# A change to a kernel

A Trainium2 kernel in raw Bass. Each change is traced through the code before it is run; then its result is given, and at the end why.

## The inputs

From the reference program:

~~~python
D_MODEL = 1024
BATCH = 1
SEQ = 256
DEPTH = 2
ATT_HEADS = 4
D_ATT = D_MODEL // 2
ATT_DV = D_ATT // ATT_HEADS
ATT_DK = ATT_DV // 2
CC_CH = D_MODEL // 4
CC_GROUPS = 4
CC_K = 31
SC_CH = D_MODEL // 4
SC_K = 3
D_MIX = D_ATT + CC_CH + SC_CH
Q_COLS = ATT_HEADS * 2 * ATT_DK
K_COLS = ATT_HEADS * 2 * ATT_DK
V_COLS = ATT_HEADS * ATT_DV
CC_COLS = 2 * CC_CH
SC_COLS = 3 * SC_CH
D_IN = Q_COLS + K_COLS + V_COLS + CC_COLS + SC_COLS
D_FF = ((8 * D_MODEL // 3 + 255) // 256) * 256
MEM_LEN = 256
XA_HEADS = 4
XA_HD = D_MODEL // XA_HEADS
Q_BLOCK = 128
EPS = 1e-6
kernel_name = "hymba_style_diffattn_conformer_shortconv_hybrid"
_drawn_inputs = setup_inputs
def setup_inputs(seed: int = 0) -> dict:
    key = jax.random.key(seed)
    ks = iter(jax.random.split(key, 40))
    def nrm(shape, scale):
        return jax.random.normal(next(ks), shape, jnp.float32) * scale
    def gain(shape):
        return 1.0 + nrm(shape, 0.02)
    L, D, F = DEPTH, D_MODEL, D_FF
    return {
        "x": nrm((BATCH, SEQ, D), 1.0),
        "mem": nrm((BATCH, MEM_LEN, D), 1.0),
        "ffn1_norm": gain((L, D)),
        "ffn1_w_gate": nrm((L, D, F), D ** -0.5),
        "ffn1_w_up": nrm((L, D, F), D ** -0.5),
        "ffn1_w_down": nrm((L, F, D), F ** -0.5),
        "mix_norm": gain((L, D)),
        "w_in": nrm((L, D, D_IN), D ** -0.5),
        "lam_q1": nrm((L, ATT_DK), 0.1),
        "lam_k1": nrm((L, ATT_DK), 0.1),
        "lam_q2": nrm((L, ATT_DK), 0.1),
        "lam_k2": nrm((L, ATT_DK), 0.1),
        "diff_subln": gain((L, ATT_DV)),
        "cc_dw": nrm((L, CC_K, CC_CH), CC_K ** -0.5),
        "cc_dw_b": nrm((L, CC_CH), 0.01),
        "cc_ln_g": gain((L, CC_CH)),
        "cc_ln_b": nrm((L, CC_CH), 0.01),
        "sc_dw": nrm((L, SC_K, SC_CH), SC_K ** -0.5),
        "w_out": nrm((L, D_MIX, D), D_MIX ** -0.5),
        "xa_norm": gain((L, D)),
        "mem_norm": gain((L, D)),
        "xa_wq": nrm((L, D, XA_HEADS * XA_HD), D ** -0.5),
        "xa_wkv": nrm((L, D, 2 * XA_HEADS * XA_HD), D ** -0.5),
        "xa_wo": nrm((L, XA_HEADS * XA_HD, D), D ** -0.5),
        "ffn2_norm": gain((L, D)),
        "ffn2_w_gate": nrm((L, D, F), D ** -0.5),
        "ffn2_w_up": nrm((L, D, F), D ** -0.5),
        "ffn2_w_down": nrm((L, F, D), F ** -0.5),
        "final_norm": gain((D,)),
    }
def setup_inputs(seed=0):
    import zlib
    import numpy as np
    out = dict(_drawn_inputs(seed))
    spreads = {}
    factors = {'ffn1_norm': 3.739,
     'lam_q1': 3.103,
     'lam_k2': 2.801,
     'diff_subln': 4.854,
     'cc_dw_b': 7.347,
     'cc_ln_g': 6.607,
     'cc_ln_b': 8.0,
     'xa_norm': 8.0,
     'mem_norm': 8.0,
     'ffn2_norm': 6.05,
     'final_norm': 2.745}
    for name, (base, spread) in spreads.items():
        noise = np.random.default_rng([zlib.crc32(name.encode()), seed]).standard_normal(out[name].shape)
        drawn = base * np.exp(spread * noise) if base else spread * noise
        out[name] = __import__('jax').numpy.asarray(drawn.astype(out[name].dtype))
    for name, factor in factors.items():
        out[name] = (out[name] * factor).astype(out[name].dtype)
    return out
~~~

## The kernel

This version passes the check below. Parts that the changes do not touch are left out, as marked.

~~~python
from contextlib import ExitStack
import concourse.bass as bass
from concourse import mybir
F32 = mybir.dt.float32
F32R = mybir.dt.float32r
BF16 = mybir.dt.bfloat16
ALU = mybir.AluOpType
ACT = mybir.ActivationFunctionType
AX_X = mybir.AxisListType.X
P = 128
EPS = 1e-6
NORMS = ("ffn1_norm", "mix_norm", "xa_norm", "ffn2_norm", "mem_norm")
D, T, L, F = 1024, 256, 2, 2816
HEADS, DK, DV = 4, 64, 128
CC, KC, KS = 256, 31, 3
XH, XD = 4, 256
KD = D // P
TT = T // P
N = 512
CF = P
STEPS = F // CF
LAST = STEPS - 1
BLOCK = 2048
RING = 3 * BLOCK
# ... lines 25 to 31 stand in the diff
FFN_BLOCKS = 3 * STEPS
MIDDLE = 11 + 8 + 4 + 4 + 4
NB = 2 * FFN_BLOCKS + MIDDLE
# ... lines 35 to 43 left out
def late_parts(l, f, c):
    if (l, f) != (0, 0) or c not in (2, 3):
        return ((0, 8),)
    return ((0, 2), (2, 4), (4, 8)) if c == 2 else ((0, 4), (4, 8))
def layer_blocks(l):
    def ffn(f):
        stage = f"ffn{f + 1}"
        for ks, c in head_order(4 * l + 3 * f):
# ... lines 52 to 62 left out
    for stage, n in (("in", NIN), ("kv", NKV), ("out", NOUT), ("q", NQ), ("o", NO)):
# ... lines 64 to 67 left out
INDEX = {name: i for i, (name, width) in enumerate(RING_BLOCKS)}
def ring_places():
    place, before, at = [], [], 0
    for i, (_, w) in enumerate(RING_BLOCKS):
        at = 0 if at + w > RING else at
# ... lines 73 to 78 left out
LINE = 64
SHIFT = 16
GROUP = 1024
# ... lines 82 to 87 stand in the diff
    for i, (name, w) in enumerate(RING_BLOCKS):
        place.append(PLACE[i] + LINE * (PLACE[i] // GROUP) + (SHIFT if lo_is_stationary(name) else 0))
        for j in range(i):
# ... lines 91 to 116 left out
class Signals:
    def __init__(self, sem, events):
        self.sem, self.order, self.n, self.next = sem, {e: i for i, e in enumerate(events)}, len(events), 0
# ... lines 120 to 126 left out
def hymba_kernel(nc, x_d, mem_d, memT_d, w_d, par_d, const_d, fin_d, out_d):
    ctx = ExitStack()
    with ctx:
        def sb(name, shape, dt=F32):
            return ctx.enter_context(nc.sbuf_tensor(name, shape, dt))
        def sem(name):
            return ctx.enter_context(nc.semaphore(name))
        def overlay(first, second):
            with nc.sbuf_tensor(*first) as early:
                pass
            return early, ctx.enter_context(nc.sbuf_tensor(*second))
# ... lines 138 to 144 left out
        def activations(at):
            both = a_room[:, at:at + 2 * KD * T].rearrange("p (k a t) -> p k a t", k=KD, a=2)
            return both, both[:, :, 0, :], both[:, :, 1, :]
        a, a_hi, a_lo = activations(0)
        b, b_hi, b_lo = activations(OFF)
        hT_room = sb("hT", [P, 2 * SLOTS_H * T + TURN], F32R)
        def hidden_places(at):
            both = hT_room[:, at:at + 2 * SLOTS_H * T].rearrange("p (a s t) -> p a s t", a=2, s=SLOTS_H)
# ... lines 153 to 159 stand in the diff
        const = sb("const", [P, NCONST])
        ident = const[:, K_ID:K_ID + P]
        mean_w = const[:, K_MEAN:K_MEAN + P]
# ... lines 163 to 176 left out
        zqk, vx_lo = overlay(("zqk", [P, 2, TT, N], F32), ("vx_lo", [P, TT, D], F32R))
        qk_hi = sb("qk_hi", [P, 2 * HEADS, T], F32R)
        mean_r = sb("mean_r", [P, P], F32R)
# ... lines 180 to 185 stand in the diff
        diag_hi, diag_lo = hT_hi[:, SLOTS_H - 1, :], hT_lo[:, SLOTS_H - 1, :]
        rinv_bc = scratch[:, 7 * T:8 * T]
        v_sb = sb("v_sb", [P, TT, N])
        u_sb = sb("u_sb", [P, TT, CC])
        gbc = sb("gbc", [P, TT, N])
        gch = sb("gch", [P, TT, CC])
        sig = sb("sig", [P, TT, CC])
# ... lines 193 to 242 left out
        GG = ctx.enter_context(nc.psum_tensor("G", [P, 4, N], F32))
        G = [GG[:, i, :] for i in range(4)]
        DD = ctx.enter_context(nc.psum_tensor("D", [P, 4, N], F32))
        DB = [DD[:, i, :] for i in range(4)]
# ... lines 247 to 260 left out
        s_blk = sem("block_multiplied")
# ... lines 262 to 271 left out
        s_ahi = sem("a_hi_ready")
        s_alo = sem("a_lo_ready")
        s_ssq = sem("ssq_ready")
        s_first = sem("first_tile_squares_ready")
        s_rinv = sem("rinv_ready")
# ... lines 277 to 282 stand in the diff
        s_xcopy = sem("x_copied_from_psum")
        s_twice = sem("twice_identity_made")
        s_gu = sem("gate_up_scaled")
# ... lines 286 to 329 left out
        ENDS = ((0, 0, N), (0, N, D), (1, 0, N), (1, N, D))
        def gu_end(l, f, c):
            ks = head_parts(4 * l + 3 * f)[-1] if c < 2 else late_parts(l, f, c)[-1]
            return INDEX[l, f"ffn{f + 1}", ("gu", c) + ks] + 1
        def chunk(l, f, c):
            return 2 * STEPS * l + STEPS * f + c + 1
        def gain(norm, k):
            c = C_GAIN + 8 * NORMS.index(norm) + k
            return par[:, c:c + 1]
        def col(c):
            return par[:, c:c + 1]
        def tok(t):
            return slice(t * P, (t + 1) * P)
# ... lines 343 to 349 stand in the diff
        def channels(d):
            return DB[d // 2][:, d % 2 * T:(d % 2 + 1) * T]
        STORED = ((0, 0, N), (0, N, D), (1, 0, N), (1, N, D))
        def x_columns(p):
            return slice(P * X_PARTS[p][0], P * X_PARTS[p][1])
        def x_landed(p):
            return 32 if p == 0 else 16
        def load_first_x(engine, t):
            engine.dma_start(x_rows[:, t, x_columns(0)], x_d[tok(t), x_columns(0)]).then_inc(s_x[0], 16)
# ... lines 359 to 364 left out
        def pair(bank):
            return bank[:, :].rearrange("p (k t) -> p k t", k=2)
# ... lines 367 to 376 left out
        def _(sp):
# ... lines 378 to 416 left out
            def load_par(l):
                if l:
                    sp.wait_ge(s_alo, 32 * l)
# ... lines 420 to 425 left out
            for i, ((l, stage, n), _) in enumerate(RING_BLOCKS):
# ... lines 427 to 435 left out
                if (l, stage, n) == (0, "ffn1", ("down", 4)):
                    sp.wait_ge(s_xT, KD)
# ... lines 438 to 446 left out
            for i in (0, 1, 3):
                t, lo, hi = STORED[i]
                sp.wait_ge(s_fin[i], 1)
                sp.dma_start(out_d[tok(t), lo:hi], y[:, t, lo:hi]).then_inc(s_out, 16)
            sp.wait_ge(s_out, 2 * 16 * TT)
        @block.gpsimd
        def _(pool):
            def rsqrt(out, mean_sq, v, n):
                nc.gpsimd.tensor_tensor(v, mean_sq, eps[:, 0:n], ALU.add)
                pool.drain()
                return nc.gpsimd.tensor_tensor(out, v, half[:, 0:n], ALU.pow)
            nc.gpsimd.memset(ident, 1.0)
            pool.drain()
# ... lines 460 to 470 left out
            pool.drain()
            def norm(l, phase):
                pool.wait_ge(s_ssq, l * 4 + phase + 1)
                if (l, phase) == (0, 0):
                    pool.wait_ge(s_first, 2)
                    nc.gpsimd.tensor_tensor(mean_sq[:, :], ssq[:, 0, :], ssq[:, 1, :], ALU.add)
                    pool.drain()
                rsqrt(rinv[:, :], mean_sq[:, :], var[:, :], TT).then_inc(s_rinv, 1)
            for l in range(L):
                norm(l, 0)
                pool.drain()
                if l == 0:
                    pool.wait_ge(s_ssm, 1)
                    rsqrt(rmem[:, :], ssm[:, :], var[:, :], TT).then_inc(s_rmem, 1)
                    pool.drain()
                norm(l, 1)
                pool.drain()
                nc.gpsimd.tensor_tensor(rms[:, :], var[:, :], root[:, :], ALU.pow)
                nc.gpsimd.tensor_tensor(qscale[:, :], rinv[:, :], per_root[:, :], ALU.mult)
                pool.drain()
# ... lines 491 to 494 left out
                for t in range(TT):
# ... lines 496 to 498 left out
                    pool.drain()
# ... lines 500 to 504 left out
        def _(act):
            A = nc.scalar.activation
            def split_block(i):
                if BEFORE[i]:
                    act.wait_ge(s_blk, BEFORE[i])
                act.wait_ge(w_in[i % LOADS], landed(i))
                A(w_hi[:, part(i)], w_raw[:, part(i)], ACT.Copy).then_inc(s_hi, 1)
            def split(l, stage, n):
                split_block(INDEX[l, stage, n] if stage[:3] == "ffn" else INDEX[l, stage, 0] + n)
            def first_hi_part(ks):
                for k in ks:
# ... lines 516 to 522 stand in the diff
                    act.wait_ge(s_xup, 4 * (q - 1) + j + 1)
                    for k in (2 * j, 2 * j + 1):
                        A(to[:, k, :], x[:, k, :], ACT.Copy, scale=gain(NORMS[q % 4], k)).then_inc(s_ahi, 1)
                def squares(j):
                    A(squared[j // 2][:, j % 2, :], x[:, 2 * j:2 * j + 2, :].rearrange("p k t -> p (k t)"), ACT.Square,
                      scale=D ** -0.5).then_inc(s_sq, 1)
# ... lines 529 to 534 left out
                squares(2)
                squares(3)
# ... lines 537 to 544 stand in the diff
                def part_of(p, c):
                    split(0, "ffn1", ("gu", c) + parts[p])
                def second_tile_squares(n):
                    act.drain()
                    for p in ((0, 1, 2), (3, 4))[n]:
                        act.wait_ge(s_x[p], x_landed(p))
                    return A(junk[:, 0:N], x_rows[:, 1, n * N:(n + 1) * N], ACT.Square, scale=D ** -0.5,
# ... lines 552 to 567 left out
                part_of(4, 1)
                second_tile_squares(1).then_inc(s_ssq, 1)
# ... lines 570 to 580 stand in the diff
            def hidden_hi(l, f, c):
                act.wait_ge(s_h, chunk(l, f, c))
# ... lines 583 to 589 stand in the diff
                A(m_hi[:, k, :], m_raw[:, k, :], ACT.Copy, scale=gain("mem_norm", k)).then_inc(s_mhi, 1)
            def memory_squares(t):
                act.drain()
                act.wait_ge(s_mem, 16)
                last = A(junk[:, :], vx[:, t, :], ACT.Square, scale=D ** -0.5, accum_out=ssm[:, t:t + 1])
                if t == TT - 1:
                    last.then_inc(s_ssm, 1)
            def ffn(l, f):
# ... lines 598 to 600 left out
                else:
                    norm_start(4 * l + 3 * f)
# ... lines 603 to 612 stand in the diff
                        split(l, stage, ("last",))
                    nexts = after_ffn(l, f) if c == LAST else []
# ... lines 615 to 617 left out
                    if c % 2 and c < STEPS - 2:
                        split(l, stage, ("down", c - 1))
                    hidden_hi(l, f, c)
                    if c % 2 and c < STEPS - 2:
                        split(l, stage, ("down", c))
# ... lines 623 to 629 stand in the diff
                        memory_squares(c - 15)
            def mixer(l):
                def q_hi(ch):
                    act.wait_ge(s_blk, INDEX[l, "in", 0] + 8 + ch)
                    A(qk_hi[:, 2 * ch:2 * ch + 2, :], Q_BANKS[ch][:, :, 0:T], ACT.Copy
# ... lines 635 to 640 left out
                act.wait_ge(s_blk, INDEX[l, "in", 0] + 4)
# ... lines 642 to 648 left out
                if l == 0:
                    act.wait_ge(s_mbc, 1)
                    A(rmem_bc[:, :], DB[3][:, 0:T], ACT.Copy, scale=float(CC)).then_inc(s_mrbc, 1)
                split(l, "in", 7)
                act.wait_ge(s_blk, INDEX[l, "in", 0] + 6)
# ... lines 654 to 665 left out
                act.drain()
# ... lines 667 to 673 left out
                act.wait_ge(s_blk, INDEX[l, "in", 0] + 11)
# ... lines 675 to 683 left out
                act.wait_ge(s_blk, INDEX[l, "in", 0] + 13)
# ... lines 685 to 712 left out
                def k_hi(i):
                    act.wait_ge(s_blk, INDEX[l, "kv", 0] + i + 1)
                    A(kx_hi[:, 2 * i:2 * i + 2, :], K_BANKS[i % 2][:, :, 0:T], ACT.Copy
                      ).then_inc(att_act.sem, att_act.one(f"kv{i}"))
                def v_hi(ch):
                    act.wait_ge(s_blk, INDEX[l, "kv", 0] + 2 * ch + 2)
                    for b in range(2):
                        last = A(vx_hi[:, b, (ch - 2) * N:(ch - 1) * N], kv_banks(ch)[b][:, :], ACT.Copy,
                                 scale=rmem[:, b:b + 1])
# ... lines 722 to 732 left out
                act.drain()
# ... lines 734 to 765 left out
                def o_hi(t):
                    act.wait_ge(att_pe.sem, att_pe.at(l, f"oT{t}"))
                    A(b_hi[:, A_ATT:, tok(t)], G[2 + t][:, :].rearrange("p (h t) -> p h t", h=HEADS), ACT.Copy,
                      scale=gsub[:, 0:1]).then_inc(att_act.sem, att_act.one(f"oT{t}"))
# ... lines 770 to 824 left out
            act.dma_start(par[:, 0:KD], par_d[0:1].rearrange("a p n -> (a p) n")[:, 0:KD]).then_inc(s_gain, 16)
# ... lines 826 to 837 left out
            def scaled(i):
                t, lo, hi = STORED[i]
                act.wait_ge(s_recip, t + 1)
                act.wait_ge(s_gained, t + 1)
                A(y[:, t, lo:hi], y[:, t, lo:hi], ACT.Copy, scale=rinv[:, t:t + 1]).then_inc(s_fin[i], 1)
            for p, (t, lo, hi) in enumerate(ENDS):
                act.drain()
# ... lines 845 to 847 left out
                if p in (1, 3):
                    act.drain()
# ... lines 850 to 855 left out
            t, lo, hi = STORED[2]
            act.dma_start(out_d[tok(t), lo:hi], y[:, t, lo:hi]).then_inc(s_out, 16)
        @block.vector
        def _(dve):
# ... lines 860 to 866 left out
            def low_part(q, k):
                hi, lo = norm_place(q)
                dve.wait_ge(s_ahi, 8 * q + k + 1)
                V.scalar_tensor_tensor(lo[:, k, :], x[:, k, :] if q else first_x(k), gain(NORMS[q % 4], k),
                                       hi[:, k, :].bitcast(F32), ALU.mult, ALU.subtract).then_inc(s_alo, 1)
            def x_update(q, j):
                if j < 3:
                    dve.wait_ge(s_bank, 3 * q + j + 1)
                else:
                    dve.wait_ge(s_blk, last_of(q // 4, LAST_STAGES[q % 4]) + 1)
                xs = x[:, 2 * j:2 * j + 2, :]
                V.scalar_tensor_tensor(xs, pair(DB[j]), FACTORS[q % 4], xs, ALU.mult, ALU.add).then_inc(s_xup, 1)
# ... lines 879 to 888 left out
            def channel_squares(q):
                dve.wait_ge(s_sq, 4 * q)
                V.tensor_tensor(v_sb[:, :, :], v_sb[:, :, :], gbc[:, :, :], ALU.add)
                dve.drain()
                V.tensor_tensor(v_sb[:, 1, :], v_sb[:, 0, :], v_sb[:, 1, :], ALU.add)
                dve.drain()
                V.tensor_tensor(channel_sum, v_sb[:, 1, 0:T], v_sb[:, 1, T:], ALU.add).then_inc(s_chsum, 1)
            def first_norm():
                dve.wait_ge(w_in[0], 16)
                V.tensor_copy(w_hi[:, part(0)], w_raw[:, part(0)]).then_inc(s_first_w, 1)
                dve.drain()
# ... lines 900 to 931 left out
                dve.wait_ge(s_mean, 16)
                V.tensor_copy(mean_r[:, :], mean_w)
# ... lines 934 to 945 stand in the diff
            def rinv_diag(l, f):
                dve.wait_ge(s_rinv, 4 * l + 3 * f + 1)
                for t in range(TT):
                    V.tensor_scalar(diag_hi[:, tok(t)], ident, rinv[:, t:t + 1], None, ALU.mult)
                dve.drain()
                for t in range(TT):
# ... lines 952 to 962 stand in the diff
                dve.wait_ge(s_silu, chunk(l, f, c))
                V.tensor_tensor(hT[:, :], gu[:, 1, :], sg[:, :], ALU.mult).then_inc(s_h, 1)
            def hidden_lo(l, f, c):
                dve.wait_ge(s_hhi, chunk(l, f, c))
                hi, lo = hidden_of(l, f)
                V.tensor_tensor(lo[:, c % SLOTS_H, :], hT[:, :], hi[:, c % SLOTS_H, :].bitcast(F32), ALU.subtract
                                ).then_inc(s_hlo, 1)
            def memory_lo(l, k):
                dve.wait_ge(s_mhi, KD * l + k + 1)
                V.scalar_tensor_tensor(m_lo[:, k, :], m_raw[:, k, :], gain("mem_norm", k),
                                       m_hi[:, k, :].bitcast(F32), ALU.mult, ALU.subtract).then_inc(s_mlo, 1)
            def ffn(l, f):
# ... lines 975 to 977 left out
                else:
                    norm_lo(4 * l + 3 * f)
                    channel_squares(4 * l + 3 * f)
                    split(l, stage, ("gu", 2, 0, 8))
# ... lines 982 to 992 stand in the diff
                    if c == STEPS - 2:
                        split(l, stage, ("last",))
                    nexts = after_ffn(l, f) if c == LAST else []
                    hidden(l, f, c)
                    if c % 2 and c < STEPS - 2:
                        split(l, stage, ("down", c - 1))
# ... lines 999 to 1008 left out
            def mixer(l):
# ... lines 1010 to 1032 left out
                def taps(ks):
                    for n, j in enumerate(ks):
# ... lines 1035 to 1044 left out
                        if n % 2 or j == ks[-1]:
                            dve.drain()
                def short_conv():
                    dve.wait_ge(conv_act.sem, conv_act.at(l, "sc0"))
                    for j in range(1, KS):
# ... lines 1050 to 1052 left out
                        dve.drain()
# ... lines 1054 to 1061 left out
                dve.wait_ge(s_blk, INDEX[l, "in", 0] + 7)
# ... lines 1063 to 1069 left out
                def q_lo(ch):
# ... lines 1071 to 1073 left out
                    dve.drain()
# ... lines 1075 to 1093 left out
                def kx_lo_part(i):
# ... lines 1095 to 1097 left out
                    dve.drain()
# ... lines 1099 to 1306 left out
            def halves_bias(t):
                V.tensor_scalar(fbias[:, t:t + 1], ssf[:, 2 * t:2 * t + 1], 4 * EPS, None, ALU.add).then_inc(s_bias, 1)
            def gained_and_scaled(i):
                t, lo, hi = STORED[i]
                V.scalar_tensor_tensor(y[:, t, lo:hi], DB[2 * (lo // N) + t][:, :], rinv[:, t:t + 1], fing[:, lo:hi],
                                       ALU.mult, ALU.mult).then_inc(s_fin[i], 1)
            def scaled(i):
                t, lo, hi = STORED[i]
                V.tensor_scalar(y[:, t, lo:hi], y[:, t, lo:hi], rinv[:, t:t + 1], None, ALU.mult).then_inc(s_fin[i], 1)
            def inverse(t):
                dve.wait_ge(s_root, t + 1)
                V.reciprocal(rinv[:, t:t + 1], froot[:, t:t + 1]).then_inc(s_recip, 1)
                dve.drain()
# ... lines 1320 to 1330 left out
        def _(pe):
            M = nc.tensor.matmul
# ... lines 1333 to 1340 left out
            def wide(l, stage, i, ahi, alo, banks, ks, cols=N, ready=None, between=None):
                whi, wlo = weights(INDEX[l, stage, i])
                for n, k in enumerate(ks):
                    if n == 2 and between is not None:
                        between()
                    if ready is not None:
                        pe.wait_ge(s_alo, ready + k + 1)
# ... lines 1348 to 1351 left out
                last.then_inc(s_blk, 1)
            def channel_products(d, hi, lo, whi, wlo, n, k, start, stop):
# ... lines 1354 to 1356 left out
                return M(channels(d), wlo[:, w], hi[:, k, :], start=False, stop=stop, skip_group_check=True)
            def first_down(l, stage, i, hi, lo, ks, between):
                whi, wlo = weights(INDEX[l, stage, i])
                for d in range(KD):
                    if d == 4:
                        between()
# ... lines 1363 to 1376 stand in the diff
                    for n, k in enumerate(ks):
                        last = channel_products(d, hi, lo, whi, wlo, n, k, False, n == 1)
# ... lines 1379 to 1395 stand in the diff
                pe.wait_ge(s_ssq, 4 * L)
                for k in range(KD):
                    for t in range(TT):
                        M(DB[2 * (k // 4) + t][:, k % 4 * P:(k % 4 + 1) * P], x[:, k, tok(t)], twice,
                          start=k % 4 == 0, stop=False, skip_group_check=True)
# ... lines 1401 to 1407 left out
            def mean_squares(q):
                pe.wait_ge(s_chsum, q)
                for t in range(TT):
                    last = M(STAT_BANKS[q % 4][:, t:t + 1], channel_sum[:, tok(t)], ones[:, 0:1], start=t == 0, stop=True,
                             skip_group_check=True)
# ... lines 1413 to 1418 left out
            def head_columns(src, whi, wlo, tiles, banks, ks, width, ready=None, between=None, low_first=False):
                def high_weights(ks=ks, first=ks[0]):
                    for k in ks:
                        if ready is not None:
                            pe.wait_ge(s_alo, ready + k + 1)
                        both = src[:, k, :, :].rearrange("p a t -> p (a t)")
                        for d in tiles:
                            at = (k - first) * width + d * P
                            last = M(banks[d], whi[:, at:at + P], both, start=k == 0 and not low_first,
                                     stop=k == KD - 1 and low_first, skip_group_check=low_first)
                    return last
                def low_weights(ks=ks, first=ks[0]):
                    for k in ks:
                        for d in tiles:
                            at = (k - first) * width + d * P
                            last = M(banks[d][:, T:], wlo[:, at:at + P], src[:, k, 0, :], start=k == 0 and low_first,
                                     stop=k == KD - 1 and not low_first, skip_group_check=low_first)
                    return last
# ... lines 1437 to 1448 left out
            def first_queries(l, q):
                for i in range(4):
                    if i == 3:
                        mean_squares(q)
                    whi, wlo = weights(INDEX[l, "q", i])
                    for h in range(2):
                        last = head_columns(a, whi, wlo, (2 * h, 2 * h + 1), G, range(2 * i, 2 * i + 2), N, ready=8 * q,
                                            low_first=h == 1)
                        if (i, h) == (3, 0):
                            last.then_inc(xa_pe.sem, xa_pe.one("q0"))
                    last.then_inc(s_blk, 1)
# ... lines 1460 to 1495 stand in the diff
                    for i in range(2):
                        for t in range(TT):
                            last = TR(bank[:, i * T + t * P:i * T + (t + 1) * P], src(t, 2 * b + i), ident)
# ... lines 1499 to 1503 left out
            def ffn(l, f):
                stage, q = f"ffn{f + 1}", 4 * l + 3 * f
                if q == 0:
# ... lines 1507 to 1510 left out
                    for k in range(1, 4):
                        gate_up(l, f, 0, range(k, k + 1), ready=0)
                        if k == 3:
                            first_x_transposes(range(4, 6))
                        gate_up(l, f, 1, range(k, k + 1))
# ... lines 1516 to 1575 stand in the diff
                wide(l, "in", 4, a_hi, a_lo, G[2:4], range(4))
                pe.wait_ge(conv_dve.sem, conv_dve.at(l, "u"))
                transpose_pairs(lambda t, i: u_sb[:, t, i * P:(i + 1) * P], [DB[0]], conv_pe, ["uT"])
# ... lines 1579 to 1586 left out
                def self_queries(ch):
                    whi, wlo = weights(INDEX[l, "in", 7 + ch])
                    head_columns(a, whi, wlo, (0, 1), (G[2:4], G[0:2])[ch], range(KD), T).then_inc(s_blk, 1)
# ... lines 1590 to 1636 left out
                pe.wait_ge(s_mlo, KD * (l + 1))
# ... lines 1638 to 1642 left out
                BETWEEN = {5: lambda: moment("mean", A_ATT, MEAN), 6: lambda: moment("var", A_ATT + 2, VAR)}
                def kv(i):
# ... lines 1645 to 1650 left out
                    if i < 4:
                        whi, wlo = weights(INDEX[l, "kv", i])
                        head_columns(m, whi, wlo, (0, 1), (DB[2:4], G[0:2])[i % 2], range(KD), T, low_first=i == 1
                                     ).then_inc(s_blk, 1)
                        return
                    wide(l, "kv", i, m_hi, m_lo, kv_banks(i // 2), range(4 * (i % 2), 4 * (i % 2) + 4),
                         between=BETWEEN.get(i))
# ... lines 1658 to 1752 left out
def kernel(**inputs):
# ... lines 1754 to 1761 left out
    at = 0
# ... lines 1763 to 1770 left out
    for l in range(L):
        def ffn(n):
            gate, up, down = (a[f"ffn{n}_w_{k}"][l] for k in ("gate", "up", "down"))
            for c in range(STEPS + 1):
                s = slice(c * CF, (c + 1) * CF)
                both = np.concatenate([gate[:, s], up[:, s]], 1)
# ... lines 1777 to 1838 left out
~~~

## The check

Each version is built for the chip and then run in the instruction-level simulator with its race detector on. The run must end, and the outputs must be finite and agree with the reference within bounds. A version can fail by a data race, a semaphore race, a deadlock, NaN or inf, wrong values, a read of memory that it has not written, or a refusal by the build. The simulator fills memory that was never written with NaN and refuses most reads of bytes that still belong to an earlier tile.

## Change 1, to the kernel above

~~~diff
--- before.py
+++ after.py
@@ -25,7 +25,7 @@
 LOADS = 16
 SLOTS_H = 4
 OFF = 48
-TURN = 32
+TURN = 16
 OUT_ORDER = (3, 2, 0, 1)
 AHEAD = 0
 PIECES = ((0, 4),)
@@ -82,6 +82,8 @@
 RING_LO = RING + LINE * (RING // GROUP)
 def lo_is_stationary(name):
     stage, piece = name[1], name[2]
+    if stage in ("ffn1", "ffn2"):
+        return piece[0] == "gu"
     return stage == "q" or (stage == "kv" and piece < 4) or (stage == "in" and piece in (7, 8))
 def lo_places():
     place = []
@@ -153,7 +155,6 @@
             return both[:, 0], both[:, 1]
         hT_hi, hT_lo = hidden_places(0)
         rows_hT = hidden_places(TURN)
-        sb("line_m", [P, 48])
         m = sb("m", [P, KD, 2, T], F32R)
         m_hi, m_lo = m[:, :, 0, :], m[:, :, 1, :]
         sb("line_const", [P, 32])
@@ -180,6 +181,7 @@
         hq_hi, hq_lo = m_hi, m_lo
         p_hi, p_lo = hT_hi, hT_lo
         scratch = zqk[:, :, :, :].rearrange("p a t n -> p (a t n)")
+        tail = scratch[:, 0:2 * T].rearrange("p (b t) -> p b t", b=2)
         gu = scratch[:, 2 * T:4 * T].rearrange("p (b t) -> p b t", b=2)
         sg = scratch[:, 4 * T:5 * T]
         hT = scratch[:, 5 * T:6 * T]
@@ -277,6 +279,8 @@
         s_diag = sem("diag_ready")
         s_bc = sem("rinv_in_psum")
         s_rbc = sem("rinv_broadcast")
+        s_tail = sem("tail_copied")
+        s_sum = sem("gate_up_summed")
         s_sq = sem("squares_of_channels_ready")
         s_chsum = sem("squares_summed")
         s_stat = sem("mean_squares_in_psum")
@@ -343,7 +347,7 @@
         def first_x(k):
             return DB[k % 4][:, k // 4 * T:(k // 4 + 1) * T]
         def norm_place(q):
-            return (b_hi, b_lo) if q % 4 in (0, 3) else (a_hi, a_lo)
+            return a_hi, a_lo
         STAT_BANKS = (DB[1], DB[1], DB[3], DB[1])
         def hidden_of(l, f):
             return rows_hT if (l, f) == (L - 1, 1) else (hT_hi, hT_lo)
@@ -516,7 +520,7 @@
                     act.wait_ge(s_xT, k + 1)
                     if k >= 4:
                         act.wait_ge(s_alo, k - 3)
-                    A(b_hi[:, k, :], first_x(k), ACT.Copy, scale=gain(NORMS[0], k)).then_inc(s_ahi, 1)
+                    A(a_hi[:, k, :], first_x(k), ACT.Copy, scale=gain(NORMS[0], k)).then_inc(s_ahi, 1)
             def norm_start(q):
                 to = norm_place(q)[0]
                 def high(j):
@@ -537,8 +541,9 @@
             def mean_squares(q):
                 act.wait_ge(s_stat, q)
                 A(mean_sq[:, :], STAT_BANKS[q % 4][:, 0:TT], ACT.Copy).then_inc(s_ssq, 1)
-            def copy_first_x():
-                for j in range(4):
+            def copy_first_x(banks):
+                act.wait_ge(s_alo, KD)
+                for j in banks:
                     A(x[:, j::4, :], pair(DB[j]), ACT.Copy).then_inc(s_xcopy, 1)
             def first_norm():
                 parts = head_parts(0)
@@ -570,11 +575,17 @@
                 part_of(5, 1)
                 split(0, "ffn1", ("gu", 2, 0, 2))
                 split(0, "ffn1", ("gu", 2, 2, 4))
+                copy_first_x(range(1))
+                copy_tail(0, 0, 0)
                 split(0, "ffn1", ("gu", 2, 4, 8))
                 split(0, "ffn1", ("gu", 3, 0, 4))
                 broadcast(0, 0)
                 silu(0, 0, 0)
+                copy_tail(0, 0, 1)
                 hidden_hi(0, 0, 0)
+            def copy_tail(l, f, c):
+                act.wait_ge(s_blk, gu_end(l, f, c))
+                A(tail[:, :, :], GG[:, 2 * (c % 2):2 * (c % 2) + 2, T:], ACT.Copy).then_inc(s_tail, 1)
             def silu(l, f, c):
                 act.wait_ge(s_gu, chunk(l, f, c))
                 A(sg[:, :], gu[:, 0, :], ACT.Silu).then_inc(s_silu, 1)
@@ -583,7 +594,7 @@
                 A(hidden_of(l, f)[0][:, c % SLOTS_H, :], hT[:, :], ACT.Copy).then_inc(s_hhi, 1)
             def broadcast(l, f):
                 act.wait_ge(s_bc, 2 * l + f + 1)
-                A(rinv_bc[:, :], G[3][:, 0:T], ACT.Copy, scale=float(CC)).then_inc(s_rbc, 1)
+                A(rinv_bc[:, :], DB[0][:, 0:T], ACT.Copy, scale=float(CC)).then_inc(s_rbc, 1)
             def memory_hi(l, k):
                 act.wait_ge(s_mraw, 16 * l + 16)
                 act.wait_ge(s_par, 16 * l + 16)
@@ -603,10 +614,14 @@
                     split(l, stage, ("gu", 2, 0, 8))
                     split(l, stage, ("gu", 3, 0, 8))
                     mean_squares(4 * l + 3 * f)
+                    copy_tail(l, f, 0)
                     broadcast(l, f)
                     silu(l, f, 0)
+                    copy_tail(l, f, 1)
                     hidden_hi(l, f, 0)
                 for c in range(1, STEPS):
+                    if c > 1:
+                        copy_tail(l, f, c)
                     if c + 2 < STEPS and ((l, f) == (0, 0) or c > 1):
                         split(l, stage, ("gu", c + 2) + late_parts(l, f, c + 2)[-1])
                     if c == STEPS - 2:
@@ -623,7 +638,7 @@
                     for i in nexts[1:]:
                         split_block(i)
                     if (l, f, c) == (0, 0, 1):
-                        copy_first_x()
+                        copy_first_x(range(1, 4))
                     if f == 0 and 7 <= c < 15:
                         memory_hi(l, c - 7)
                     if (l, f) == (0, 0) and 15 <= c < 17:
@@ -934,12 +949,15 @@
                 part_of(5, 1)
                 split(0, "ffn1", ("gu", 2, 0, 2))
                 split(0, "ffn1", ("gu", 2, 2, 4))
+                pair_sum(0, 0, 0)
                 dve.wait_ge(s_id, 1)
                 rinv_diag(0, 0)
                 split(0, "ffn1", ("gu", 2, 4, 8))
                 pair_scale(0, 0, 0)
                 split(0, "ffn1", ("gu", 3, 0, 4))
                 hidden(0, 0, 0)
+                dve.drain()
+                pair_sum(0, 0, 1)
                 hidden_lo(0, 0, 0)
             def twice_identity():
                 V.tensor_scalar(twice, ident, 2.0, None, ALU.mult).then_inc(s_twice, 1)
@@ -952,11 +970,15 @@
                     last = V.scalar_tensor_tensor(diag_lo[:, tok(t)], ident, rinv[:, t:t + 1], diag_hi[:, tok(t)].bitcast(F32),
                                                   ALU.mult, ALU.subtract)
                 last.then_inc(s_diag, 1)
+            def pair_sum(l, f, c):
+                dve.wait_ge(s_tail, chunk(l, f, c))
+                V.tensor_tensor(gu[:, :, :], GG[:, 2 * (c % 2):2 * (c % 2) + 2, 0:T], tail[:, :, :], ALU.add
+                                ).then_inc(s_sum, 1)
             def pair_scale(l, f, c):
                 if c == 0:
                     dve.wait_ge(s_rbc, 2 * l + f + 1)
-                dve.wait_ge(s_blk, gu_end(l, f, c))
-                V.tensor_tensor(gu[:, :, :], pair(G[c % 4]),
+                dve.drain()
+                V.tensor_tensor(gu[:, :, :], gu[:, :, :],
                                 rinv_bc[:, :].rearrange("p (b t) -> p b t", b=1).to_broadcast([P, 2, T]), ALU.mult
                                 ).then_inc(s_gu, 1)
             def hidden(l, f, c):
@@ -982,11 +1004,16 @@
                     if 4 * l + 3 * f == 4 * L - 1:
                         twice_identity()
                     rinv_diag(l, f)
+                    pair_sum(l, f, 0)
                     split(l, stage, ("gu", 3, 0, 8))
                     pair_scale(l, f, 0)
                     hidden(l, f, 0)
+                    dve.drain()
+                    pair_sum(l, f, 1)
                     hidden_lo(l, f, 0)
                 for c in range(1, STEPS):
+                    if c > 1:
+                        pair_sum(l, f, c)
                     pair_scale(l, f, c)
                     if c + 2 < STEPS and ((l, f) == (0, 0) or c > 1):
                         split(l, stage, ("gu", c + 2) + late_parts(l, f, c + 2)[-1])
@@ -1363,14 +1390,15 @@
                     for n, k in enumerate(ks):
                         last = channel_products(d, hi, lo, whi, wlo, n, k, n == 0, False)
                 last.then_inc(s_blk, 1)
-            def down(l, stage, i, hi, lo, ks, start, between=None):
+            def down(l, stage, i, hi, lo, ks, start, between=None, done=1):
                 whi, wlo = weights(INDEX[l, stage, i])
                 for n, k in enumerate(ks):
                     if n == 1 and between is not None:
                         between()
                     for d in range(KD):
                         last = channel_products(d, hi, lo, whi, wlo, n, k, start and n == 0, False)
-                last.then_inc(s_blk, 1)
+                if done:
+                    last.then_inc(s_blk, done)
             def last_down(q, hi, lo, ks):
                 whi, wlo = weights(last_of(q // 4, LAST_STAGES[q % 4]))
                 for d in range(KD):
@@ -1379,17 +1407,16 @@
                     if d in (1, 3, 5):
                         last.then_inc(s_bank, 1)
                 last.then_inc(s_blk, 1)
-            def token_products(t, at, hi, lo, whi, wlo, n, k, stop):
-                w = slice(n * D + at, n * D + at + T)
-                out = DB[2 * (at // N) + t][:, at % N:at % N + T]
-                M(out, hi[:, k, tok(t)], whi[:, w], start=False, stop=False, skip_group_check=True)
-                M(out, hi[:, k, tok(t)], wlo[:, w], start=False, stop=False, skip_group_check=True)
-                return M(out, lo[:, k, tok(t)], whi[:, w], start=False, stop=stop, skip_group_check=True)
+            def token_products(c, t, hi, lo, whi, wlo, n, k, stop):
+                w = slice(n * D + c * N, n * D + (c + 1) * N)
+                M(DB[2 * c + t][:, :], hi[:, k, tok(t)], whi[:, w], start=False, stop=False, skip_group_check=True)
+                M(DB[2 * c + t][:, :], hi[:, k, tok(t)], wlo[:, w], start=False, stop=False, skip_group_check=True)
+                return M(DB[2 * c + t][:, :], lo[:, k, tok(t)], whi[:, w], start=False, stop=stop, skip_group_check=True)
             def token_down(l, stage, i, hi, lo, k):
                 whi, wlo = weights(INDEX[l, stage, i])
-                for at in range(0, D, T):
+                for c in range(2):
                     for t in range(TT):
-                        last = token_products(t, at, hi, lo, whi, wlo, 0, k, False)
+                        last = token_products(c, t, hi, lo, whi, wlo, 0, k, False)
                 last.then_inc(s_blk, 1)
             def residual_by_token():
                 pe.wait_ge(s_twice, 1)
@@ -1460,36 +1487,61 @@
             def queries(l, h, between):
                 whi, wlo = weights(INDEX[l, "q", 2 + h])
                 head_columns(a, whi, wlo, (0, 1), (DB[0:2], DB[2:4])[h - 2], range(KD), T, between=between).then_inc(s_blk, 1)
-            def gate_up(l, f, c, ks, ready=None):
+            def gate_up(l, f, c, ks, ready=None, low_first=False, between=None, middle=None):
                 for (bl, stage, n), _ in RING_BLOCKS:
                     if (bl, stage) == (l, f"ffn{f + 1}") and n[0:2] == ("gu", c) and n[2] <= ks[0] < n[3]:
                         k0, k1 = n[2:4]
                         whi, wlo = weights(INDEX[bl, stage, n])
-                for k in ks:
-                    if ready is not None:
-                        pe.wait_ge(s_alo, ready + k + 1)
-                    for u in range(2):
-                        out = G[c % 4][:, u * T:(u + 1) * T]
-                        w = slice((2 * (k - k0) + u) * P, (2 * (k - k0) + u + 1) * P)
-                        M(out, whi[:, w], b_hi[:, k, :], start=(k, u) == (0, 0), stop=False, skip_group_check=True)
-                        M(out, whi[:, w], b_lo[:, k, :], start=False, stop=False, skip_group_check=True)
-                        last = M(out, wlo[:, w], b_hi[:, k, :], start=False, stop=k == KD - 1, skip_group_check=True)
+                banks = G[2 * (c % 2):2 * (c % 2) + 2]
+                def high_weights(ks=ks):
+                    for k in ks:
+                        if ready is not None:
+                            pe.wait_ge(s_alo, ready + k + 1)
+                        both = a[:, k, :, :].rearrange("p a t -> p (a t)")
+                        for b in range(2):
+                            at = (2 * (k - k0) + b) * P
+                            last = M(banks[b], whi[:, at:at + P], both, start=k == 0 and not low_first,
+                                     stop=k == KD - 1 and low_first, skip_group_check=low_first)
+                    return last
+                def low_weights(ks=ks):
+                    for k in ks:
+                        for b in range(2):
+                            at = (2 * (k - k0) + b) * P
+                            last = M(banks[b][:, T:], wlo[:, at:at + P], a[:, k, 0, :], start=k == 0 and low_first,
+                                     stop=k == KD - 1 and not low_first, skip_group_check=low_first)
+                    return last
+                if low_first:
+                    low_weights()
+                    if between is not None:
+                        between()
+                    last = high_weights()
+                elif len(ks) == KD:
+                    if middle is not None:
+                        high_weights(ks[:4])
+                        middle()
+                        high_weights(ks[4:-1])
+                    else:
+                        high_weights(ks[:-1])
+                    low_weights(ks[:1])
+                    high_weights(ks[-1:])
+                    last = low_weights(ks[1:])
+                else:
+                    high_weights()
+                    last = low_weights()
                 if ks[-1] == k1 - 1:
-                    last.then_inc(s_blk, 1)
+                    last.then_inc(s_blk, 1 if between is None else 3)
             def first_gate_up():
                 whi, wlo = w_hi[:, part(0)], w_lo[:, part_lo(0)]
-                out = [G[0][:, u * T:(u + 1) * T] for u in range(2)]
                 pe.wait_ge(s_first_w, 1)
                 pe.wait_ge(s_ahi, 1)
-                for u in range(2):
-                    M(out[u], whi[:, u * P:(u + 1) * P], b_hi[:, 0, :], start=u == 0, stop=False, skip_group_check=True)
+                for b in range(2):
+                    M(G[b][:, 0:T], whi[:, b * P:(b + 1) * P], a[:, 0, 0, :], start=True, stop=False)
                 pe.wait_ge(s_lo, 1)
-                for u in range(2):
-                    M(out[u], wlo[:, u * P:(u + 1) * P], b_hi[:, 0, :], start=False, stop=False, skip_group_check=True)
+                for b in range(2):
+                    M(G[b][:, T:], wlo[:, b * P:(b + 1) * P], a[:, 0, 0, :], start=False, stop=False)
                 pe.wait_ge(s_alo, 1)
-                for u in range(2):
-                    last = M(out[u], whi[:, u * P:(u + 1) * P], b_lo[:, 0, :], start=False, stop=False,
-                             skip_group_check=True)
+                for b in range(2):
+                    last = M(G[b][:, T:], whi[:, b * P:(b + 1) * P], a[:, 0, 1, :], start=False, stop=False)
                 last.then_inc(s_blk, 1)
             def transpose_pairs(src, banks, signals_, names):
                 for b, bank in enumerate(banks):
@@ -1516,60 +1568,58 @@
                     first_x_transposes(range(6, 8))
                     gate_up(l, f, 0, range(4, 6), ready=0)
                     gate_up(l, f, 0, range(6, 8), ready=0)
-                    gate_up(l, f, 1, range(4, 6))
+                    gate_up(l, f, 1, range(4, 6), low_first=True)
                     gate_up(l, f, 1, range(6, 8))
                 else:
-                    for k in range(KD):
+                    for k in range(0, KD, 2):
                         if k == 6:
                             mean_squares(q)
-                        gate_up(l, f, 0, range(k, k + 1), ready=8 * q)
-                        gate_up(l, f, 1, range(k, k + 1))
+                        gate_up(l, f, 0, range(k, k + 2), ready=8 * q)
+                        gate_up(l, f, 1, range(k, k + 2), low_first=True)
                 rows = q == 4 * L - 1
                 def rinv_broadcast():
                     pe.wait_ge(s_diag, 2 * l + f + 1)
-                    M(G[3][:, 0:T], mean_r[:, :], diag_hi, start=True, stop=False)
-                    M(G[3][:, 0:T], mean_r[:, :], diag_lo, start=False, stop=True).then_inc(s_bc, 1)
-                def down_chunk(c):
+                    if q == 0:
+                        pe.wait_ge(s_xcopy, 1)
+                    M(DB[0][:, 0:T], mean_r[:, :], diag_hi, start=True, stop=False)
+                    M(DB[0][:, 0:T], mean_r[:, :], diag_lo, start=False, stop=True).then_inc(s_bc, 1)
+                def down_chunk(c, done):
                     pe.wait_ge(s_hlo, chunk(l, f, c))
                     if (q, c) == (0, 0):
                         pe.wait_ge(s_xcopy, 4)
                     if rows:
                         token_down(l, stage, ("down", c), *rows_hT, c % SLOTS_H)
                     else:
-                        down(l, stage, ("down", c), hT_hi, hT_lo, (c % SLOTS_H,), c == 0)
+                        down(l, stage, ("down", c), hT_hi, hT_lo, (c % SLOTS_H,), c == 0, done=done)
+                def down_pair(c, done=1):
+                    down_chunk(c, done)
+                    down_chunk(c + 1, done)
                 for c in range(2, STEPS):
+                    pe.wait_ge(s_sum, chunk(l, f, c - 2))
+                    early = c % 2 and 3 < c < STEPS - 2 and not rows
+                    if c % 2 == 0:
+                        for ks in late_parts(l, f, c):
+                            gate_up(l, f, c, range(*ks), low_first=ks[0] == 2 if (q, c) == (0, 2) else False,
+                                    middle=rinv_broadcast if q and c == 2 else None)
+                            if (q, c, ks) == (0, 2, (0, 2)):
+                                rinv_broadcast()
+                    else:
+                        for ks in late_parts(l, f, c):
+                            gate_up(l, f, c, range(*ks), low_first=True, between=(lambda: down_pair(c - 3, 0)) if early else None)
                     if c == 3 and rows:
                         residual_by_token()
-                    if c == 3:
-                        pe.wait_ge(s_rbc, 2 * l + f + 1)
-                    if c > 3:
-                        pe.wait_ge(s_gu, chunk(l, f, c - 4))
-                    if c == 2:
-                        gate_up(l, f, c, range(0, 2))
-                        if q:
-                            gate_up(l, f, c, range(2, 4))
-                        rinv_broadcast()
-                        if not q:
-                            gate_up(l, f, c, range(2, 4))
-                        gate_up(l, f, c, range(4, 8))
-                    else:
-                        for ks in late_parts(l, f, c):
-                            gate_up(l, f, c, range(*ks))
-                    if c % 2 and c < STEPS - 2:
-                        down_chunk(c - 3)
-                        down_chunk(c - 2)
-                down_chunk(STEPS - 4)
-                down_chunk(STEPS - 3)
+                    if c % 2 and c < STEPS - 2 and not early:
+                        down_pair(c - 3)
+                down_pair(STEPS - 4)
                 pe.wait_ge(s_hlo, chunk(l, f, LAST))
                 ks = ((STEPS - 2) % SLOTS_H, LAST % SLOTS_H)
                 if not rows:
                     last_down(q, hT_hi, hT_lo, ks)
                     return
                 whi, wlo = weights(last_of(l, stage))
-                for t, lo, hi in ENDS:
-                    for at in range(lo, hi, T):
-                        for n, k in enumerate(ks):
-                            last = token_products(t, at, *rows_hT, whi, wlo, n, k, n == 1)
+                for t, at, end in ENDS:
+                    for n, k in enumerate(ks):
+                        last = token_products(at // N, t, *rows_hT, whi, wlo, n, k, n == 1)
                     last.then_inc(s_piece, 1)
             def mixer(l):
                 first_blocks(l, 4 * l + 1)
~~~

### Trace

1. The hunks in order.
 - `TURN` 32→16 moves `rows_hT`.
 - `lo_is_stationary` adds `SHIFT` to the "gu" low parts.
 - The `line_m` pad is dropped.
 - `tail` is new, on `scratch[:, 0:2 * T]`; semaphores `s_tail` and `s_sum` are new.
 - `norm_place` always returns `a`.
 - ACT: first norm to `a_hi`, `copy_first_x(banks)` with a wait on `s_alo`, `copy_tail`, `broadcast` from `DB[0]`.
 - DVE: `pair_sum`, and `pair_scale` in place on `gu`.
 - PE: `down` gains `done`, `token_products` becomes N wide, `gate_up` uses banks `2*(c%2)` and the next, `first_gate_up` is rewritten, `rinv_broadcast` goes to `DB[0]`, down pairs move inside odd `gate_up` calls, and the waits on `s_rbc` and `s_gu` are removed.

2. Arithmetic. `high_weights` streams `a[:, k]` as hi then lo, 512 columns: 0:T gets hi·hi and T: gets whi·a_lo. `low_weights` adds wlo·a_hi into T:. So `pair_sum`, columns 0:T plus `tail`, gives the three old products. Gate is bank 0 and up is bank 1, matching `gu[:, 0]` and `gu[:, 1]`. Each output is at most one 2 KiB bank.

3. Start flags. High first: k=0 starts the whole bank. Low first (c=1 for q>0, and every odd c from 3): k=0 starts on T:, which per the Trainium skill's PSUM page clears the bits of the whole bank, so the following high pass overwrites 0:T and adds on T:. The full-K even path orders high 0–6, low 0, high 7, low 1–7; only high k=0 starts. The values are sound.

4. `first_gate_up`: `M(G[b][:, 0:T], ..., start=True, stop=False)`, then `M(G[b][:, T:], ..., start=False, stop=False)`, without `skip_group_check`. The first clears the bits of the bank, so the T: write overwrites and the next adds. Could the group check object to a T: write in a group opened on 0:T? If it works by zero region it sees one open group. If it works by address it could refuse. The printed lines do not settle this, and it remains the residual risk.

5. Bank reuse in G. `gate_up(c)` is preceded by `pe.wait_ge(s_sum, chunk(l, f, c - 2))`. `pair_sum(c-2)` waits `s_tail`, which follows ACT's read of the same banks. So both readers finish before PE writes: c=2 waits chunk 0, c=3 chunk 1, c=21 chunk 19. ACT and DVE never read one pair together, because `s_tail` separates them.

6. Is `tail` overwritten early? `copy_tail(1)` follows `silu(0)`, which waits `s_gu` of chunk 0, after `pair_sum(0)`. For c≥2 it follows `hidden_hi(c-1)`, which waits `s_h`, after `pair_sum(c-1)`. At a new ffn the norm chain lies between. The bytes overlay `vx_lo`/`zqk` like `gu` does; `copy_tail` in f=1 waits for gate-up matmuls, which PE issues after cross-attention, and matmuls complete in program order.

7. `gu` in place. `pair_sum(1)` overwrites `gu` after `hidden(0)`, which waited `s_silu`, and a `dve.drain()` stands between. `pair_sum(c)` for later c stands where `pair_scale(c)` wrote before, after `hidden_lo(c-1)`; that waits `s_hhi`, which ACT raises only after `s_h` of `hidden(c-1)` completes. `pair_scale` drains before reading `gu`. One PSUM input with one SBUF input is legal.

8. `DB[0]` for the broadcast, q=0. It holds first_x 0 and 4. ACT's `copy_first_x(range(1))` waits `s_alo` ≥ 8, so DVE's reads of all DB banks are over; PE waits `s_xcopy` ≥ 1. The later `range(1, 4)` copies touch `DB[1..3]` and bring the count to 4, for which `down_chunk(0)` waits. For q>0, `s_diag` follows `s_rinv`, which follows the sum of squares of every updated x, so `x_update` has left `DB[0]`.

9. The removed `s_rbc` wait: can PE overwrite `DB[0]` before ACT reads it? The first overwrite is `down_chunk(0)` or, for rows, `residual_by_token` after `gate_up(3)`. c=3 waits `s_sum` of chunk 1; `pair_sum(1)` follows `pair_scale(0)`, which waits `s_rbc`. Ordered.

10. Early downs. `early` holds for c=5..19 odd, not rows. c=5 runs `down_pair(2)`, c=19 runs `down_pair(16)`; c=3 runs pair 0 afterwards, and pair 18 follows the loop. Every chunk to 19 is covered once; `last_down` takes 20 and 21. The two downs add 0 and the gate-up adds 3, so `s_blk` keeps its total, and a wait for `gu_end(c)` is met only later.

11. Deadlock there? Inside c=5, PE needs `s_hlo` of chunk 3. ACT in trip 3 needs `copy_tail(3)`, the split of gu 5, silu, and the splits of down 2 and 3. With a ring of three 2048-wide places, gu 5 replaces an older gate-up and downs 2 and 3 replace downs 0 and 1, all multiplied by then. At c=7, downs 4 and 5 replace 2 and 3, counted at the end of c=5. The lines that compute BEFORE are left out, but the order gu, gu, down, down matches.

12. Hidden slots: `hidden_hi(c)` overwrites slot c%4, so down(c-4) must be done. For c=8, down 4 ran inside gate-up 7; for c=9, down 5 did too. `s_tail` after `gu_end(c)` carries it.

13. First ffn order. ACT: splits, copy of bank 0, `copy_tail(0)`, splits, `broadcast`, `silu(0)`, `copy_tail(1)`. DVE: `pair_sum(0)`, `rinv_diag`, split, `pair_scale(0)`, `hidden(0)`, `pair_sum(1)`. PE at c=2: wait `s_sum` 1, part (0,2), broadcast, remaining parts; c=3 waits `s_sum` 2. No cycle. In other ffns the broadcast sits after k=3 and `rinv_diag` precedes `pair_sum(0)`; no cycle there either.

14. `a` instead of `b`. Both are views of `a_room`, with b 48 columns later. At q=3 ACT writes a[0..5], ending at column 3072, while `last_down` may still read b[6], starting at 3120, if its pieces are k=6,7; a[6] waits the last `s_blk`. At q=1 and q=4, `s_bank` follows the last gate-up read of `a`.

15. Low weight places. gu blocks shift by 16; down blocks start on multiples of 1024 if all other widths are such, where `LINE` inserts 64. The end is at most 4096+256+16+2048 = 6416, under `RING_LO` 6528. The rest of `lo_places` is left out.

16. `rows_hT` at 16: slot 2 overlaps `diag_hi` by 16 columns, but `hidden_hi(2)` follows gate-up 2, which contains the broadcast. In `head_columns`-like q>0 heads, steps of two k still end on a block boundary if `head_parts`, left out, has even pieces.

17. Weighing. No printed access is found unordered and no cycle is found. The riskiest new access is the broadcast in `DB[0]`, closed by `pe.wait_ge(s_xcopy, 1)` and `pe.wait_ge(s_sum, chunk(l, f, c - 2))`. The main remaining danger is the group check in `first_gate_up`, then unseen aliases of `scratch[:, 0:2 * T]`. The forecast is that it passes.

Verdict before the run: it passes the check (chance of passing: 71 in 100).

### Result

The version passed the check. It also gave the right result on a Trainium2 chip.

## Why change 1 passed

A near version failed with a data race:

~~~text
PsumBankConflict: PSUM bank conflict (core 0): Activation READ(G) and the earlier PE WRITE(G) both use PSUM bank 2, partitions 0-31, and nothing orders them: the earlier instruction is PE instruction #310 and engine Activation is only synchronized with PE instructions through #275.
Prior Instruction I-5058 :  PE Matmult out=[dt.float32@G_set+1024:[[2048, 128], [1, 512]]] in=[dt.float32r@a_set+2560:[[4144, 128], [1, 512]], dt.float32r@w_hi_set+1280:[[6144, 128], [1, 128]]] start_tensor_calc=False stop_tensor_calc=False tile_size=(128, 128) tile_position=(0, 0) 
[cut]
~~~

From that version to this one (the hunks that bear on the fault; one other is left out):

~~~diff
--- before.py
+++ after.py
@@ -1392,5 +1391,5 @@
                         last = channel_products(d, hi, lo, whi, wlo, n, k, n == 0, False)
                 last.then_inc(s_blk, 1)
-            def down(l, stage, i, hi, lo, ks, start, between=None):
+            def down(l, stage, i, hi, lo, ks, start, between=None, done=1):
                 whi, wlo = weights(INDEX[l, stage, i])
                 for n, k in enumerate(ks):
@@ -1399,5 +1398,6 @@
                     for d in range(KD):
                         last = channel_products(d, hi, lo, whi, wlo, n, k, start and n == 0, False)
-                last.then_inc(s_blk, 1)
+                if done:
+                    last.then_inc(s_blk, done)
             def last_down(q, hi, lo, ks):
                 whi, wlo = weights(last_of(q // 4, LAST_STAGES[q % 4]))
@@ -1530,5 +1530,5 @@
                     last = low_weights()
                 if ks[-1] == k1 - 1:
-                    last.then_inc(s_blk, 1)
+                    last.then_inc(s_blk, 1 if between is None else 3)
             def first_gate_up():
                 whi, wlo = w_hi[:, part(0)], w_lo[:, part_lo(0)]
@@ -1584,5 +1584,5 @@
                     M(DB[0][:, 0:T], mean_r[:, :], diag_hi, start=True, stop=False)
                     M(DB[0][:, 0:T], mean_r[:, :], diag_lo, start=False, stop=True).then_inc(s_bc, 1)
-                def down_chunk(c):
+                def down_chunk(c, done):
                     pe.wait_ge(s_hlo, chunk(l, f, c))
                     if (q, c) == (0, 0):
@@ -1591,8 +1591,8 @@
                         token_down(l, stage, ("down", c), *rows_hT, c % SLOTS_H)
                     else:
-                        down(l, stage, ("down", c), hT_hi, hT_lo, (c % SLOTS_H,), c == 0)
-                def down_pair(c):
-                    down_chunk(c)
-                    down_chunk(c + 1)
+                        down(l, stage, ("down", c), hT_hi, hT_lo, (c % SLOTS_H,), c == 0, done=done)
+                def down_pair(c, done=1):
+                    down_chunk(c, done)
+                    down_chunk(c + 1, done)
                 for c in range(2, STEPS):
                     pe.wait_ge(s_sum, chunk(l, f, c - 2))
@@ -1606,5 +1606,5 @@
                     else:
                         for ks in late_parts(l, f, c):
-                            gate_up(l, f, c, range(*ks), low_first=True, between=(lambda: down_pair(c - 3)) if early else None)
+                            gate_up(l, f, c, range(*ks), low_first=True, between=(lambda: down_pair(c - 3, 0)) if early else None)
                     if c == 3 and rows:
                         residual_by_token()
~~~

The place most easily broken is the odd gate-up that now wraps a down pair. For c = 5 to 19 odd, in every ffn but the last (`not rows`), `gate_up` runs `low_weights()`, then `between()`, then `high_weights()`. PE therefore issues two down chunks before the last gate-up products.

ACT's `copy_tail` reads `GG[:, 2 * (c % 2):2 * (c % 2) + 2, T:]` after `act.wait_ge(s_blk, gu_end(l, f, c))`. `gu_end` is the gate-up block's ring index plus one, so `s_blk` is a plain count of finished blocks.

In the near version each down inside `between` added 1 at once. After the first of them, `s_blk` already equalled `gu_end(c)`, while `high_weights` had yet to write the banks.

The message fits: Activation READ(G) against a PE Matmult into PSUM bank 2, the first bank of an odd c, with a 512-column moving operand, as `high_weights` has, and `start_tensor_calc=False`. The exact chunk is not printed; c = 5 is likely.

Here `down_pair(c - 3, 0)` leaves the two increments out, and `last.then_inc(s_blk, 1 if between is None else 3)` puts all three on the final high-weights matmul. The count reaches `gu_end(c)` only with that matmul complete. The rule is the code's own counting; that matmuls complete in program order comes from the Trainium skill's TensorE page.

The trace in hindsight. Step 10 decided it: "The two downs add 0 and the gate-up adds 3", so the wait "is met only later". It counts correctly but does not spell out the race that this prevents, and step 17 names the `DB[0]` broadcast as the riskiest access instead.

Step 7 holds for `gu`, though it leaves the last link unsaid: `s_hhi` follows `s_h` of `hidden(c-1)`, which itself reads `gu[:, 1, :]` and has waited `s_silu` for the read of `gu[:, 0, :]` by `silu`, so both readers are done.

The pass settles step 4's doubt for this build: the group check accepts `first_gate_up`. Steps 11, 15 and 16 rested on left-out lines (BEFORE, part of `lo_places`, `head_parts`), as did step 17's "unseen aliases"; the checker reported nothing there. Step 15's "at most" 6416 does not bound every block: a 1024-wide down block placed at 5120 would end at 5120+320+1024 = 6464, still under `RING_LO` 6528.

To carry over. When work that increments a counting semaphore is moved inside another block's instructions, check that no increment inside lets a wait for the outer block's count pass before that block's last write.
